# Order of PSUM bank seeding against first products, gate loads issued ahead of their sums, and a wider constant tile

A Trainium2 kernel in Tile, reviewed for correctness before it was run.

## The reference

~~~python
import jax, jax.numpy as jnp
from jax import lax
import numpy as np
D_MODEL = 2048
BATCH = 1
SEQ = 256
DEPTH = 1
N_MIXERS = 2
EXPAND = 2
BRANCH_WIDTH = EXPAND * D_MODEL
SC_WIDTH = 3
LRU_CONV_WIDTH = 4
LRU_HEAD_DIM = 256
LRU_HEADS = BRANCH_WIDTH // LRU_HEAD_DIM
RGLRU_C = 8.0
N_CONV_LAYERS = (DEPTH + 1) // N_MIXERS
N_LRU_LAYERS = DEPTH // N_MIXERS
EPS = 1e-6
kernel_name = "hybrid_shortconv_rglru_adaln"
def rmsnorm(x, g):
    xf = x.astype(jnp.float32)
    y = xf * lax.rsqrt(jnp.mean(xf * xf, axis=-1, keepdims=True) + EPS)
    return (y * g.astype(jnp.float32)).astype(x.dtype)
def adaln(h, c, w, b):
    mod = jnp.einsum('bd,df->bf', jax.nn.silu(c), w) + b
    shift, scale, gate = jnp.split(mod, 3, axis=-1)
    h = h * (1.0 + scale[:, None, :]) + shift[:, None, :]
    return h, gate
def causal_depthwise_conv(u, w):
    width, e = w.shape
    rhs = w[:, None, :].astype(u.dtype)
    return lax.conv_general_dilated(
        u, rhs, window_strides=(1,), padding=[(width - 1, 0)],
        dimension_numbers=('NWC', 'WIO', 'NWC'), feature_group_count=e)
def short_conv_mixer(h, w_in, conv_w, w_out):
    proj = jnp.einsum('bsd,de->bse', h, w_in)
    b_gate, c_gate, v, g = jnp.split(proj, 4, axis=-1)
    u = causal_depthwise_conv(c_gate * v, conv_w)
    y = b_gate * u * jax.nn.silu(g)
    return jnp.einsum('bse,ed->bsd', y, w_out)
def _linear_recurrence_combine(left, right):
    a_l, b_l = left
    a_r, b_r = right
    return a_l * a_r, a_r * b_l + b_r
def rglru_mixer(h, w_in, conv_w, conv_b, w_a, b_a, w_x, b_x, lam, w_out):
    proj = jnp.einsum('bsd,de->bse', h, w_in)
    v, g = jnp.split(proj, 2, axis=-1)
    v = causal_depthwise_conv(v, conv_w) + conv_b
    bsz, seq, e = v.shape
    n_heads, head_dim = w_a.shape[0], w_a.shape[1]
    vh = v.reshape(bsz, seq, n_heads, head_dim)
    r = jax.nn.sigmoid(jnp.einsum('bshi,hij->bshj', vh, w_a) + b_a).reshape(bsz, seq, e)
    i = jax.nn.sigmoid(jnp.einsum('bshi,hij->bshj', vh, w_x) + b_x).reshape(bsz, seq, e)
    log_a = -RGLRU_C * r.astype(jnp.float32) * jax.nn.softplus(-lam.astype(jnp.float32))
    a = jnp.exp(log_a)
    norm_mult = jnp.sqrt(-jnp.expm1(2.0 * log_a))
    b = norm_mult * (i * v).astype(jnp.float32)
    _, hs = lax.associative_scan(_linear_recurrence_combine, (a, b), axis=1)
    y = hs.astype(h.dtype) * jax.nn.silu(g)
    return jnp.einsum('bse,ed->bsd', y, w_out)
def setup_inputs(seed: int = 0) -> dict:
    key = jax.random.key(seed)
    ks = jax.random.split(key, 24)
    D, E, H, Dh = D_MODEL, BRANCH_WIDTH, LRU_HEADS, LRU_HEAD_DIM
    nA, nB = N_CONV_LAYERS, N_LRU_LAYERS
    f32 = jnp.float32
    n = lambda k, shape, s: jax.random.normal(k, shape, f32) * s
    x = jax.random.normal(ks[0], (BATCH, SEQ, D), f32)
    c = jax.random.normal(ks[1], (BATCH, D), f32)
    norm_g = 1.0 + n(ks[2], (DEPTH, D), 0.02)
    ada_w = n(ks[3], (DEPTH, D, 3 * D), 0.5 * D ** -0.5)
    ada_b = n(ks[4], (DEPTH, 3 * D), 0.02)
    sc_w_in = n(ks[5], (nA, D, 4 * E), D ** -0.5)
    sc_conv_w = n(ks[6], (nA, SC_WIDTH, E), SC_WIDTH ** -0.5)
    sc_w_out = n(ks[7], (nA, E, D), E ** -0.5)
    lru_w_in = n(ks[8], (nB, D, 2 * E), D ** -0.5)
    lru_conv_w = n(ks[9], (nB, LRU_CONV_WIDTH, E), LRU_CONV_WIDTH ** -0.5)
    lru_conv_b = n(ks[10], (nB, E), 0.02)
    lru_w_a = n(ks[11], (nB, H, Dh, Dh), Dh ** -0.5)
    lru_b_a = n(ks[12], (nB, H, Dh), 0.02)
    lru_w_x = n(ks[13], (nB, H, Dh, Dh), Dh ** -0.5)
    lru_b_x = n(ks[14], (nB, H, Dh), 0.02)
    a_pow_c = jax.random.uniform(ks[15], (nB, E), f32, minval=0.9, maxval=0.999)
    a0 = a_pow_c ** (1.0 / RGLRU_C)
    lru_lambda = jnp.log(a0) - jnp.log1p(-a0)
    lru_w_out = n(ks[16], (nB, E, D), E ** -0.5)
    final_g = 1.0 + n(ks[17], (D,), 0.02)
    return {
        "x": x, "c": c, "norm_g": norm_g, "ada_w": ada_w, "ada_b": ada_b,
        "sc_w_in": sc_w_in, "sc_conv_w": sc_conv_w, "sc_w_out": sc_w_out,
        "lru_w_in": lru_w_in, "lru_conv_w": lru_conv_w, "lru_conv_b": lru_conv_b,
        "lru_w_a": lru_w_a, "lru_b_a": lru_b_a, "lru_w_x": lru_w_x, "lru_b_x": lru_b_x,
        "lru_lambda": lru_lambda, "lru_w_out": lru_w_out, "final_g": final_g,
    }
def reference(x, c, norm_g, ada_w, ada_b, sc_w_in, sc_conv_w, sc_w_out,
              lru_w_in, lru_conv_w, lru_conv_b, lru_w_a, lru_b_a, lru_w_x, lru_b_x,
              lru_lambda, lru_w_out, final_g):
    for layer in range(DEPTH):
        j = layer // N_MIXERS
        h = rmsnorm(x, norm_g[layer])
        h, gate = adaln(h, c, ada_w[layer], ada_b[layer])
        if layer % N_MIXERS == 0:
            y = short_conv_mixer(h, sc_w_in[j], sc_conv_w[j], sc_w_out[j])
        else:
            y = rglru_mixer(h, lru_w_in[j], lru_conv_w[j], lru_conv_b[j],
                            lru_w_a[j], lru_b_a[j], lru_w_x[j], lru_b_x[j],
                            lru_lambda[j], lru_w_out[j])
        x = x + gate[:, None, :] * y
    return rmsnorm(x, final_g)
_drawn_inputs = setup_inputs
def setup_inputs(seed=0):
    import zlib
    import numpy as np
    out = dict(_drawn_inputs(seed))
    spreads = {}
    factors = {'norm_g': 5.944, 'ada_b': 2.767, 'final_g': 2.829}
    for name, (base, spread) in spreads.items():
        noise = np.random.default_rng([zlib.crc32(name.encode()), seed]).standard_normal(out[name].shape)
        drawn = base * np.exp(spread * noise) if base else spread * noise
        out[name] = __import__('jax').numpy.asarray(drawn.astype(out[name].dtype))
    for name, factor in factors.items():
        out[name] = (out[name] * factor).astype(out[name].dtype)
    return out
~~~

## The kernel before

This version passed the check below.

~~~python
from contextlib import ExitStack, contextmanager
import concourse.bass as bass
import concourse.tile as tile
from concourse import mybir
from concourse._compat import with_exitstack
from concourse.masks import make_identity
F32 = mybir.dt.float32
F32R = mybir.dt.float32r
AF = mybir.ActivationFunctionType
ALU = mybir.AluOpType
P = 128
D = 2048
E = 4096
T = 256
KT = D // P
NCT = E // P
TT = T // P
EPS = 1e-6
CT = 4
NCH = 4
NS = CT * NCH
ADA = [2] * 8
QUARTERS = (1, 2, 3, 0)
SLOT = 2048
ASLOT = 1024
NSLOT = KT // CT + 4 * NCH
LOAD = 0.19
ALOAD = 1.55
PRODUCTS = 0.343
VBLOCK = 0.143
VPIECE = 1.5
VSUM = 1.22
SBLOCK = 0.119
SCOPY = 1.03
SSEED = 2.05
WLAG = 6.0
ALAG = 9.0
WAHEAD = 14.0
AAHEAD = 6.0
RAW0 = 22.9
FIRST = 24.0
ISSUE_US = 2.0
TURN_US = 1.0
EARLY_US = 2.0
CONV_AT = 44
LOAD_US = 2.65
PIECE_US = 1.47
PRODUCT_US = 0.1133
HI_US = 1.9
LO_US = 2.28
SUM_US = 1.5
STALL_US = 0.4
AHEAD_US = 3.0
ADD_US = 1.22
COPY_US = 1.03
TOTAL_US = 1.9
FEATURE_US = 0.5
SHARE = 1.5
PACE = (0, 0, 1, 1, 2, 2, 2, 2, 2, 1)
def plan():
    steps, ready = [], [0.0] * ADA[0]
    done = {}
    pieces = [(sum(ADA[:g]), nk, i) for g, nk in enumerate(ADA) if g for i in range(4 * nk)]
    load, pe, dve, act = 0.0, 4.0, 0.0, 0.0
    burst = SLOT // P
    credit = 0.0
    def ada():
        nonlocal load, dve
        piece = pieces.pop(0)
        load = max(load, dve - AAHEAD) + ALOAD
        dve = max(dve, load + 2.0) + VPIECE
        if piece[2] == 4 * piece[1] - 1:
            ready.extend([dve + ALAG] * piece[1])
        return piece
    def products(n, need):
        nonlocal load, pe, dve, act, credit
        between = []
        load = max(load, pe - WAHEAD)
        pe = max(pe, need, load + min(n, burst) * LOAD + WLAG) + n * PRODUCTS
        for s0 in range(0, n, burst):
            sn = min(burst, n - s0)
            load += sn * LOAD
            act = max(act, load + 2.0) + sn * SBLOCK
            dve = max(dve, load + 2.0) + sn * VBLOCK
            credit += SHARE * sn / burst
            between.append([])
            while pieces and credit >= 1.0:
                credit -= 1.0
                between[-1].append(ada())
        return between
    order = [((ch, ch + 1), q) for ch in range(0, NCH, 2) for q in QUARTERS]
    new = [((0,), QUARTERS[0]), ((1,), QUARTERS[0])] + order[1:]
    while new or any(k < KT for k in done.values()):
        before = []
        hi = sum(r <= pe for r in ready)
        if new:
            p = new.pop(0)
            k0 = done[p] = 0
            if p not in order:
                del done[p]
                done[order[0]] = hi
        else:
            old = [p for p in order if done[p] < KT]
            p = old[0] if hi == KT else min(old, key=lambda p: done[p])
            k0 = done[p]
            while hi == k0:
                while len(ready) == hi:
                    before.append(ada())
                    credit -= 1.0
                pe = max(pe, ready[hi])
                hi = sum(r <= pe for r in ready)
        between = products((hi - k0) * CT * len(p[0]), ready[hi - 1])
        hows = []
        for _ in p[0]:
            seed = k0 > 0 and act < dve
            if k0 == 0:
                act += SCOPY
            elif seed:
                act += SSEED
            else:
                dve += VSUM
            hows.append(seed)
        steps.append((before, *p, k0, hi, hows, between))
        if p in order:
            done[p] = hi
    blocks = [b for step in steps for b in step[-1]][: len(PACE)]
    some = [piece for b in blocks for piece in b]
    for b, n in zip(blocks, PACE):
        b[:], some = some[:n], some[n:]
    blocks[-1].extend(some)
    return steps
@with_exitstack
def short_conv_layer(ctx: ExitStack, tc: tile.TileContext, x, c, norm_g, ada_w, ada_b, w_in, conv_w, w_out, final_g, out):
    nc = tc.nc
    PSUM = bass.MemoryType.PSUM
    line = ctx.enter_context(tc.tile_pool(name="line", bufs=1, side="right"))
    line.tile([P, 56], F32, tag="line", name="line")
    const = ctx.enter_context(tc.tile_pool(name="const", bufs=1))
    const.tile([P, 32], F32, tag="line0", name="line0")
    adap = ctx.enter_context(tc.tile_pool(name="adap", bufs=2))
    wpool = ctx.enter_context(tc.tile_pool(name="wpool", bufs=2))
    psum = ctx.enter_context(tc.tile_pool(name="psum", bufs=3, space=PSUM))
    hpool = ctx.enter_context(tc.tile_pool(name="hpool", bufs=1, side="right"))
    line2 = ctx.enter_context(tc.tile_pool(name="line2", bufs=1, side="right"))
    line2.tile([P, 48], F32, tag="line2", name="line2")
    slots = ctx.enter_context(tc.tile_pool(name="slots", bufs=NSLOT, side="right"))
    def slot(shape, name, dtype=F32):
        return slots.tile(shape, dtype, tag="slot", name=name)
    def raw_tile(name):
        return wpool.tile([P, SLOT], F32, tag="raw", name=name, bufs=3)
    after = mybir.DependencyInfo(mybir.DependencyClass.NoSync, mybir.DependencyReason.DATA)
    @contextmanager
    def in_order():
        traced = nc.cur_bb.bb.instructions
        n = len(traced)
        yield
        last = {}
        for ins in list(traced[n:]):
            if ins.engine in last:
                tc.add_manual_dep(ins, last[ins.engine], after, reason="in order")
            last[ins.engine] = ins.name
        ended.update(last)
    @contextmanager
    def behind(last, advance=False):
        traced = nc.cur_bb.bb.instructions
        n = len(traced)
        yield
        for ins in list(traced[n:]):
            if ins.engine in last:
                tc.add_manual_dep(ins, last[ins.engine], after, reason="behind")
        if advance:
            last.update((ins.engine, ins.name) for ins in list(traced[n:]) if ins.engine in last)
    @contextmanager
    def later(n):
        now = tc.cur_priority
        tc.cur_priority = now + n
        yield
        tc.cur_priority = now
    def first_load(raw, k):
        col = QUARTERS[0] * E
        nc.sync.dma_start(raw[:, k * CT * P : (k + 1) * CT * P], w_in[0, k * P : (k + 1) * P, col : col + CT * P])
    ended = {}
    pinned = ctx.enter_context(ExitStack())
    pinned.enter_context(in_order())
    rows1 = const.tile([80, P], F32, tag="rows1", name="rows1")
    rows2 = const.tile([96, P], F32, tag="rows2", name="rows2")
    HX = D // 2
    GIVE = 300
    IDLE = (2, 2, 3, 2, 2, 2, 1, 1)
    xt = [[slot([P, HX], f"x{t}{dh}") for dh in range(2)] for t in range(TT)]
    for t in range(TT):
        for dh in range(2):
            nc.sync.dma_start(xt[t][dh], x[t * P : (t + 1) * P, dh * HX : (dh + 1) * HX])
    nc.scalar.dma_start(rows1[64:80, :], c.rearrange("o (k p) -> (o k) p", p=P))
    adas = ada_w[0].rearrange("(k p) (s f) -> p k s f", p=P, s=3)
    NK0 = ADA[0]
    first_ada = []
    for n in range(KT // 4):
        at = wpool.tile([P, SLOT], F32, tag=("lo", "hi")[n % 2], name="at0", bufs=3)
        at = at.rearrange("p (k s f) -> p k s f", k=4, s=2)
        if n == 0:
            wpool.tile([P, 32], F32, tag="line3", name="line3", bufs=1)
        for j, kk in ((0, 2), (2, 2)) if n < 3 else ((0, 2), (2, 1), (3, 1)):
            for s in range(2):
                nc.sync.dma_start(at[:, j : j + kk, s, :], adas[:, 4 * n + j : 4 * n + j + kk, s, 0 : NK0 * P])
        first_ada.extend(at[:, i] for i in range(4))
    raw0 = slot([P, NK0 * CT * P], "raw0")
    for k in range(NK0):
        first_load(raw0, k)
    ident = const.tile([P, P], F32, tag="ident", name="ident")
    make_identity(nc, ident)
    nc.gpsimd.dma_start(rows1[0:16, :], norm_g.rearrange("o (k p) -> (o k) p", p=P))
    nc.gpsimd.dma_start(rows1[16:48, :], ada_b[0:1, 0 : 2 * D].rearrange("o (k p) -> (o k) p", p=P))
    ones_e = const.tile([P, P], F32R, tag="ones", name="ones")
    ones = ones_e.bitcast(F32)
    nc.vector.memset(ones, 1.0)
    eps_t = const.tile([P, 1], F32, tag="eps", name="eps_t")
    nc.vector.memset(eps_t, EPS)
    vec = const.tile([P, 48], F32, tag="vec", name="vec")
    cw = const.tile([P, 96], F32, tag="cw", name="cw")
    silu_c = const.tile([P, KT], F32, tag="silu", name="silu_c")
    def turn(rows, lo, n, dst):
        tp = psum.tile([P, 512], F32, tag="sm", name="tp_v", bufs=2)[:, : n - lo]
        nc.tensor.transpose(tp, rows[lo:n, :], ident[lo:n, lo:n])
        if dst is not None:
            nc.vector.tensor_copy(dst, tp)
        return tp
    turned = [psum.tile([P, CT, T], F32, tag="mm", name="tp_x") for _ in range(3)]
    ones_r = slot([P, 2 * T], "ones_r", F32R)
    nc.vector.memset(ones_r.bitcast(F32), 1.0)
    def idle(n, where):
        for _ in range(IDLE[n]):
            both = ones_r.bitcast(F32) if n < 3 else ones_r
            nc.tensor.matmul(where[:, 0:2, :], both[:, 0:P], both, start=True, stop=True, skip_group_check=True)
    warm = const.tile([P, 1], F32, tag="warm", name="warm")
    silu = nc.scalar.activation(silu_c, turn(rows1, 64, 80, None), AF.Silu)
    root = nc.scalar.activation(warm, eps_t, AF.Sqrt)
    tc.add_manual_dep(root.ins, silu.ins.name, after, reason="one change of table")
    idle(0, turned[2])
    tp_v = turn(rows1, 0, 48, None)
    gT = vec[:, 0:16]
    b_shift = vec[:, 16:32]
    b_scale1 = vec[:, 32:48]
    b_both = vec[:, 16:48].rearrange("p (s k) -> p s k", s=2)
    sh_sc = const.tile([P, KT // 2, 2], F32, tag="shsc", name="sh_sc")
    idle(1, turned[2])
    idle(2, turned[2])
    ssq = const.tile([P, 2, TT], F32, tag="ssq", name="ssq")
    rstd = const.tile([P, TT], F32, tag="rstd", name="rstd")
    junk = hpool.tile([P, TT, HX], F32, tag="big", name="junk")
    for t in range(TT):
        for dh in range(2):
            if t == 0:
                sq = nc.scalar.activation(junk[:, t], xt[t][dh], AF.Square, accum_out=ssq[:, dh, t : t + 1])
                tc.add_manual_dep(sq.ins, root.ins.name, after, reason="one change of table")
            else:
                nc.vector.scalar_tensor_tensor(
                    out=junk[:, t], in0=xt[t][dh], scalar=1.0, in1=xt[t][dh], op0=ALU.mult, op1=ALU.mult,
                    accum_out=ssq[:, dh, t : t + 1],
                )
    nc.scalar.copy(vec, tp_v)
    nc.vector.tensor_tensor(out=rstd, in0=ssq[:, 0, :], in1=ssq[:, 1, :], op=ALU.add)
    nc.scalar.activation(rstd, rstd, AF.Sqrt, bias=eps_t, scale=1.0 / D)
    nc.vector.reciprocal(rstd, rstd)
    hT = hpool.tile([P, KT, 2 * T], F32R, tag="big", name="hT")
    hh_ = hT[:, :, 0:T]
    hl_ = hT[:, :, T : 2 * T]
    xs = [slot([P, CT, T], f"xs{j}") for j in range(KT // CT)]
    def scaled_x(j):
        c = slice(j % 2 * CT * P, (j % 2 + 1) * CT * P)
        for t in range(TT):
            xp = xt[t][j // 2][:, c]
            nc.scalar.activation(xp, xp, AF.Copy, scale=rstd[:, t : t + 1])
    def turn_x(tp, j):
        for i in range(CT):
            c = slice((j % 2 * CT + i) * P, (j % 2 * CT + i + 1) * P)
            for t in range(TT):
                nc.tensor.transpose(tp[:, i, t * P : (t + 1) * P], xt[t][j // 2][:, c], ident)
    shift = const.tile([P, KT], F32, tag="shift", name="shift")
    scale = const.tile([P, KT], F32, tag="scale", name="scale")
    def modulate(k0, nk, sums):
        ks = slice(k0, k0 + nk)
        if nk == 1:
            nc.vector.tensor_scalar(
                out=scale[:, ks], in0=sums[1], scalar1=b_scale1[:, ks], scalar2=gT[:, ks], op0=ALU.add, op1=ALU.mult
            )
            nc.scalar.activation(shift[:, ks], sums[0], AF.Identity, bias=b_shift[:, ks])
        else:
            nc.vector.tensor_tensor(out=scale[:, ks], in0=sums[1], in1=b_scale1[:, ks], op=ALU.add)
            nc.vector.tensor_tensor(out=scale[:, ks], in0=scale[:, ks], in1=gT[:, ks], op=ALU.mult)
            nc.vector.tensor_tensor(out=shift[:, ks], in0=sums[0], in1=b_shift[:, ks], op=ALU.add)
        for k in range(k0, k0 + nk):
            features(k, scale[:, k : k + 1], shift[:, k : k + 1])
    def features(k, sc, sh):
        hf = xs[k // CT][:, k % CT, :]
        nc.scalar.activation(hh_[:, k], hf, AF.Identity, bias=sh, scale=sc)
        nc.vector.tensor_scalar(out=hf, in0=hf, scalar1=sc, scalar2=sh, op0=ALU.mult, op1=ALU.add)
        nc.vector.tensor_tensor(out=hl_[:, k], in0=hf, in1=hh_[:, k].bitcast(F32), op=ALU.subtract)
    def split(raw, n, lo_tag="lo"):
        hi = wpool.tile([P, SLOT], F32R, tag="hi", name="hi", bufs=3)
        lo = wpool.tile([P, SLOT], F32R, tag=lo_tag, name="lo", bufs=3)
        nc.scalar.copy(hi[:, :n], raw[:, :n])
        nc.vector.tensor_tensor(out=lo[:, :n], in0=raw[:, :n], in1=hi[:, :n].bitcast(F32), op=ALU.subtract)
        return hi, lo
    ON_PE = (7, 11, 13, 15)
    sums0 = [psum.tile([P, 2, 2 * P], F32, tag="sm", name="sum0", bufs=2)[:, :, 0:P] for _ in range(NK0)]
    gv0 = adap.tile([P, 2, 2 * P], F32, tag="gv", name="gv0")[:, :, 0 : NK0 * P]
    def sum0(k, f, rows, cols):
        for s in range(2):
            nc.tensor.matmul(
                sums0[f][:, s, :], rows[:, s, f * P : (f + 1) * P], cols,
                start=k == ON_PE[0] and s == 0, stop=k is None, skip_group_check=True,
            )
    def sum_of(n, f):
        k = ON_PE[n]
        sum0(k, f, first_ada[k], silu_c[:, k : k + 1].to_broadcast([P, P]))
    def sum0_of(n):
        for f in range(NK0):
            sum_of(n, f)
    for k in range(KT):
        c_k = silu_c[:, k : k + 1]
        if k == 0:
            nc.vector.tensor_scalar_mul(gv0, first_ada[k], c_k)
        elif k not in ON_PE:
            nc.vector.scalar_tensor_tensor(out=gv0, in0=first_ada[k], scalar=c_k, in1=gv0, op0=ALU.mult, op1=ALU.add)
    nc.vector.tensor_scalar_add(b_scale1, b_scale1, 1.0)
    scaled_x(0)
    scaled_x(1)
    turn_x(turned[0], 0)
    nc.scalar.copy(xs[0], turned[0])
    scaled_x(2)
    turn_x(turned[1], 1)
    idle(3, turned[2])
    sum0_of(0)
    scaled_x(3)
    nc.scalar.copy(xs[1], turned[1])
    turn_x(turned[2], 2)
    nc.scalar.copy(xs[2], turned[2])
    turned.append(psum.tile([P, CT, T], F32, tag="mm", name="tp_x"))
    idle(4, turned[3])
    turn_x(turned[3], 3)
    nc.scalar.copy(xs[3], turned[3])
    for k in range(NK0):
        nc.scalar.activation(xs[0][:, k, :], xs[0][:, k, :], AF.Copy, scale=gT[:, k : k + 1])
    tp_idle = psum.tile([P, CT, T], F32, tag="mm", name="tp_idle")
    sum0_of(1)
    idle(5, tp_idle)
    sum0_of(2)
    idle(6, tp_idle)
    for f in range(NK0):
        sum_of(3, f)
        sum0(None, f, gv0, ones)
    idle(7, tp_idle)
    hi0 = wpool.tile([P, SLOT], F32R, tag="hi", name="hi", bufs=3)
    lo0 = wpool.tile([P, SLOT], F32R, tag="lo", name="lo", bufs=3)
    w = CT * P
    for k in range(NK0):
        nc.vector.tensor_tensor(out=sh_sc[:, k], in0=sums0[k][:, :, 0], in1=b_both[:, :, k], op=ALU.add)
    for k in range(NK0):
        c = slice(k * w, (k + 1) * w)
        nc.scalar.copy(hi0[:, c], raw0[:, c])
        nc.vector.tensor_tensor(out=lo0[:, c], in0=raw0[:, c], in1=hi0[:, c].bitcast(F32), op=ALU.subtract)
        features(k, sh_sc[:, k, 1:2], sh_sc[:, k, 0:1])
    def taps(ct, u, cv):
        for i in range(2):
            nc.vector.scalar_tensor_tensor(
                out=u[:, 1 + i : T], in0=cv[:, 0 : T - 1 - i], scalar=cw[:, 32 - 32 * i + ct : 33 - 32 * i + ct],
                in1=u[:, 1 + i : T], op0=ALU.mult, op1=ALU.add,
            )
    def conv(ct, u, cv):
        nc.scalar.activation(u, cv, AF.Copy, scale=cw[:, 64 + ct : 65 + ct])
        taps(ct, u, cv)
    def split_y(dst, y):
        nc.scalar.copy(dst[:, :, 0, :], y)
        nc.vector.tensor_tensor(out=dst[:, :, 1, :], in0=y, in1=dst[:, :, 0, :].bitcast(F32), op=ALU.subtract)
    acc = {}
    sums = {}
    def ada_load(k0, nk, piece):
        w = nk * P
        kk = ASLOT // (2 * w)
        j = piece * kk
        at = adap.tile([P, ASLOT], F32, tag="at", name="at", bufs=4)
        at4 = at.rearrange("p (k s f) -> p k s f", k=kk, s=2)
        for s in range(2):
            nc.sync.dma_start(at4[:, :, s, :], adas[:, j : j + kk, s, k0 * P : k0 * P + w])
        return at4
    def ada_sums(k0, nk, piece, at4):
        if piece == 0:
            sums[k0] = adap.tile([P, 2, 2 * P], F32, tag="gv", name="gv")
        gv = sums[k0][:, :, 0 : nk * P]
        kk = ASLOT // (2 * nk * P)
        for i in range(kk):
            k = piece * kk + i
            c_k = silu_c[:, k : k + 1]
            if k == 0:
                nc.vector.tensor_scalar_mul(gv, at4[:, i], c_k)
            else:
                nc.vector.scalar_tensor_tensor(out=gv, in0=at4[:, i], scalar=c_k, in1=gv, op0=ALU.mult, op1=ALU.add)
    def ada_turn(k0, nk):
        tp = psum.tile([P, 4, P], F32, tag="sm", name="tp_g", bufs=2)
        gv = sums[k0][:, :, 0 : nk * P]
        for o in range(2 * nk):
            nc.tensor.transpose(tp[:, o, :], gv[:, o // nk, (o % nk) * P : (o % nk + 1) * P], ident)
        return tp
    def ada_total(nk, tp):
        gs = const.tile([P, 4], F32, tag="gs", name="gs", bufs=2)
        for o in range(2 * nk):
            nc.scalar.activation(tp[:, o, :], tp[:, o, :], AF.Copy, accum_out=gs[:, o : o + 1])
        return gs[:, 0:nk], gs[:, nk : 2 * nk]
    opener = [None]
    def product(dst, hi, lo, k, i, begins, left, ends):
        w, h = ((hi, hh_), (hi, hl_), (lo, hh_))[i]
        mm = last_mm[0] = nc.tensor.matmul(dst, w, h[:, k], start=begins and left, stop=ends, skip_group_check=True)
        if begins and left:
            opener[0] = mm
        elif begins:
            tc.add_manual_dep(mm.ins, opener[0].ins.name, after, reason="the bank's flags are cleared first")
    def chunk_products(bank, hi, lo, o0, k, k0, k1, seed=False, late=False):
        begins = k == k0 and not seed
        terms = [(m, i) for i in (0, 2, 1) for m in range(CT)] if late else [(m, i) for m in range(CT) for i in range(3)]
        for m, i in terms:
            o = slice(o0 + m * P, o0 + (m + 1) * P)
            product(bank[:, m, :], hi[:, o], lo[:, o], k, i, begins and i == 0, m % 2 == 0, k == k1 - 1 and (m, i) == terms[-1])
    last_mm = [None]
    def opening_products(bank, hi, lo, w, o0, s0, sk, k1):
        terms = [(i, m, t) for ts in ((0, 1), (2,)) for i in range(sk) for m in range(CT) for t in ts]
        for i, m, t in terms:
            o = slice(i * w + o0 + m * P, i * w + o0 + (m + 1) * P)
            k = s0 + i
            product(
                bank[:, m, :], hi[:, o], lo[:, o], k, t, k == 0 and t == 0, m % 2 == 0,
                k == k1 - 1 and (i, m, t) == terms[-1],
            )
    def keep(ch, q, k0, bank, seed=False):
        if k0 == 0 or seed:
            if k0 == 0:
                acc[ch, q] = slot([P, CT, T], f"acc{ch}{q}")
            nc.scalar.copy(acc[ch, q], bank)
        else:
            nc.vector.tensor_tensor(out=acc[ch, q], in0=bank, in1=acc[ch, q], op=ALU.add)
    flat = []
    for n, (before, chs, q, k0, k1, seeds, between) in enumerate(plan()):
        assert not before
        w = len(chs) * CT * P
        for s0, some in zip(range(k0, k1, SLOT // w), between):
            flat.append((n, chs, q, k0, k1, seeds, w, s0, min(SLOT // w, k1 - s0), some))
    N = len(flat)
    todo = [item for b, block in enumerate(flat) for item in [("w", b)] + [("a", p) for p in block[-1]]][1:]
    raws, parted = {}, {0: (hi0, lo0)}
    waiting, turning, totals, whole_sums, scaled = [], [], [], [], []
    banks = {}
    clock = dict(dma=RAW0, pe=FIRST, dve=RAW0 - ISSUE_US, act=FIRST)
    ready = [NK0]
    ys = []
    mixing = []
    whole = [0] * NCH
    def spend(engine, us, since=0.0):
        clock[engine] = max(clock[engine], since) + us
        return clock[engine]
    last_load = [None]
    def issue():
        while todo:
            free = [i for i, (kind, item) in enumerate(todo) if not held(kind, item)]
            if not free or free[0] and todo[free[0]][0] == "a":
                return
            kind, item = todo.pop(free[0])
            if kind == "w":
                _, chs, q, _, _, _, w, s0, sk, _ = flat[item]
                n = sk * w
                col = q * E + chs[0] * CT * P
                raws[item] = raw_tile("raw_s")
                last_load[0] = nc.sync.dma_start(
                    raws[item][:, :n].rearrange("p (k f) -> p k f", k=sk),
                    w_in[0, s0 * P : (s0 + sk) * P, col : col + w].rearrange("(k p) f -> p k f", p=P),
                )
                raws[item, "at"] = spend("dma", LOAD_US * n / SLOT, clock["dve"] + ISSUE_US)
            else:
                at4 = ada_load(*item)
                waiting.append((item, at4, spend("dma", PIECE_US, clock["dve"] + ISSUE_US)))
    def held(kind, item):
        return item > 3 and item - 3 not in parted if kind == "w" else len(waiting) == 4
    def high(b):
        _, _, _, _, _, _, w, _, sk, _ = flat[b]
        n = sk * w
        while b not in raws:
            sum_one()
        hi = wpool.tile([P, SLOT], F32R, tag="hi", name="hi", bufs=3)
        nc.scalar.copy(hi[:, :n], raws[b][:, :n])
        spend("act", HI_US * n / SLOT, raws.pop((b, "at")))
        return hi, n, clock["act"]
    def low(b, hi, n, at):
        lo = wpool.tile([P, SLOT], F32R, tag="lo", name="lo", bufs=3)
        nc.vector.tensor_tensor(out=lo[:, :n], in0=raws.pop(b)[:, :n], in1=hi[:, :n].bitcast(F32), op=ALU.subtract)
        parted[b] = hi, lo
        spend("dve", LO_US * n / SLOT, at)
        issue()
    def sum_one():
        (k0, nk, piece), at4, at = waiting.pop(0)
        ada_sums(k0, nk, piece, at4)
        spend("dve", SUM_US, at)
        if piece == 4 * nk - 1:
            turning.append((k0, nk, clock["dve"]))
        issue()
    def sum_some(end, stall):
        while waiting and waiting[0][2] <= clock["dve"] + stall and max(clock["dve"], waiting[0][2]) + SUM_US <= end:
            sum_one()
    def turn_sums(by):
        while turning and turning[0][2] <= by:
            k0, nk, _ = turning.pop(0)
            totals.append((k0, nk, ada_turn(k0, nk)))
    def total_sums():
        while totals:
            k0, nk, tp = totals.pop(0)
            whole_sums.append((k0, nk, ada_total(nk, tp)))
            spend("act", TOTAL_US, clock["pe"])
    def all_scales():
        while whole_sums:
            k0, nk, (sums_shift, sums_scale) = whole_sums.pop(0)
            ks = slice(k0, k0 + nk)
            nc.vector.tensor_tensor(out=scale[:, ks], in0=sums_scale, in1=b_scale1[:, ks], op=ALU.add)
            nc.vector.tensor_tensor(out=scale[:, ks], in0=scale[:, ks], in1=gT[:, ks], op=ALU.mult)
            nc.vector.tensor_tensor(out=shift[:, ks], in0=sums_shift, in1=b_shift[:, ks], op=ALU.add)
            spend("dve", STALL_US)
            scaled.append((k0, nk))
    def all_features():
        while scaled:
            k0, nk = scaled.pop(0)
            for k in range(k0, k0 + nk):
                features(k, scale[:, k : k + 1], shift[:, k : k + 1])
            ready[0] = k0 + nk
            spend("act", nk * FEATURE_US)
            spend("dve", 2 * nk * FEATURE_US)
    def get_ready(k):
        while ready[0] < k:
            while not turning and not totals and not whole_sums and not scaled:
                issue()
                sum_one()
            turn_sums(clock["dve"])
            total_sums()
            all_scales()
            all_features()
    passes = {block[0]: block for block in flat}
    def open_bank(n, j):
        _, chs, q, _, _, seeds, _, _, _, _ = passes[n]
        banks[n, j] = psum.tile([P, CT, T], F32, tag="mm", name="mm_s")
        if seeds[j]:
            nc.scalar.copy(banks[n, j], acc[chs[j], q])
            spend("act", COPY_US)
    def close_bank(n, j):
        _, chs, q, k0, k1, seeds, _, _, _, _ = passes[n]
        ch = chs[j]
        keep(ch, q, k0, banks[n, j], seeds[j])
        spend(*(("act", COPY_US) if k0 == 0 or seeds[j] else ("dve", ADD_US)), clock["pe"])
        whole[ch] += k1 == KT
        if k1 == KT and whole[ch] == 4:
            for h in range(0, CT, 2):
                mixing.extend(mixed(ch, h))
    def mixed(ch, h):
        cq, vq, gq, bq = (acc[ch, q][:, h : h + 2, :] for q in QUARTERS)
        cts = [(j, ch * CT + h + j) for j in range(2)]
        def taken():
            nc.vector.tensor_tensor(out=cq, in0=cq, in1=vq, op=ALU.mult)
            nc.scalar.activation(gq, gq, AF.Silu)
            for j, ct in cts:
                nc.scalar.activation(vq[:, j, :], cq[:, j, :], AF.Copy, scale=cw[:, 64 + ct : 65 + ct])
        def turned():
            for j, ct in cts:
                taps(ct, vq[:, j, :], cq[:, j, :])
            nc.vector.tensor_tensor(out=gq, in0=gq, in1=bq, op=ALU.mult)
            nc.vector.tensor_tensor(out=vq, in0=vq, in1=gq, op=ALU.mult)
            ys.append(slot([P, 2, 2, T], f"y{len(ys)}", F32R))
            nc.scalar.copy(ys[-1][:, :, 0, :], vq)
        def low():
            nc.vector.tensor_tensor(out=ys[-1][:, :, 1, :], in0=vq, in1=ys[-1][:, :, 0, :].bitcast(F32), op=ALU.subtract)
        return [(SUM_US / 2, taken), (2 * SUM_US, turned), (SUM_US / 2, low)]
    def mix_some(end):
        while mixing and clock["dve"] + mixing[0][0] <= end:
            us, do = mixing.pop(0)
            do()
            spend("dve", us)
    issue()
    clock["dve"] = FIRST
    low(1, *high(1))
    open_bank(0, 0)
    ended_pass = None
    for b, (n, chs, q, k0, k1, seeds, w, s0, sk, _) in enumerate(flat):
        us = sk * len(chs) * CT * 3 * PRODUCT_US
        begin, end = clock["pe"], clock["pe"] + us
        last = s0 + sk == k1
        for e in ("dve", "act"):
            clock[e] = max(clock[e], begin)
        early = b + 2 < N and raws.get((b + 2, "at"), begin) > begin - EARLY_US
        for closing in (early, not early):
            if closing:
                if ended_pass is not None:
                    close_bank(ended_pass, len(passes[ended_pass][1]) - 1)
                    ended_pass = None
            else:
                nxt = b + 2 < N and high(b + 2)
        if nxt:
            sum_some(nxt[2] + STALL_US, HI_US)
            all_scales()
            low(b + 2, *nxt)
        all_features()
        get_ready(s0 + sk)
        if last and n + 1 in passes:
            open_bank(n + 1, 0)
            if len(chs) == 1 and len(passes[n + 1][1]) == 2:
                open_bank(n + 1, 1)
        adds = last and len(chs) == 2 and k0 > 0 and not seeds[0]
        sum_some(end + AHEAD_US, STALL_US)
        mix_some(end + AHEAD_US)
        hi, lo = parted.pop(b)
        parted[b] = None
        for j in range(len(chs)):
            bank = banks[n, j]
            if b == 0:
                for k in range(NK0):
                    chunk_products(bank, hi, lo, k * w, k, k0, k1, late=True)
            elif k0 == 0:
                opening_products(bank, hi, lo, w, j * CT * P, s0, sk, k1)
            else:
                for i in range(sk):
                    chunk_products(bank, hi, lo, i * w + j * CT * P, s0 + i, k0, k1, seeds[j])
            if j == 0:
                clock["pe"] = begin + us / len(chs)
                turn_sums(clock["pe"] - TURN_US)
                if last and len(chs) == 2:
                    close_bank(n, 0)
                    if n + 1 in passes:
                        open_bank(n + 1, 1)
                total_sums()
        clock["pe"] = end
        if last:
            ended_pass = n
        if ready[0] == KT:
            pinned.close()
        if b == CONV_AT:
            nc.sync.dma_start(rows2[:, :], conv_w.rearrange("w (k p) -> (w k) p", p=P))
            turn(rows2, 0, 96, cw)
    close_bank(ended_pass, len(passes[ended_pass][1]) - 1)
    for us, do in mixing:
        do()
    ys.extend(slot([P, 2, 2, T], f"y{j}", F32R) for j in range(len(ys), NCT // 2))
    gates = [slot([P, 2, 512], f"gate{j}") for j in range(2)]
    zs = [slot([P, 2, 2, T], f"z{j}") for j in range(2)]
    for j in range(2):
        nc.sync.dma_start(
            gates[j].rearrange("p a f -> p (a f)"),
            ada_b[0:1, 2 * D + j * 1024 : 2 * D + (j + 1) * 1024].partition_broadcast(P),
        )
    def gate(dc):
        return gates[dc // 2][:, dc % 2, :]
    gate_todo = [(dc, j) for dc in range(4) for j in range(0, KT, 2)]
    gacc = [None]
    def gate_piece():
        if not gate_todo:
            return
        dc, j = gate_todo.pop(0)
        at = adap.tile([P, ASLOT], F32, tag="at", name="at_g", bufs=4)
        at3 = at.rearrange("p (k f) -> p k f", k=2)
        with later(GIVE):
            gate_sums(dc, j, at3)
    def gate_sums(dc, j, at3):
        at = nc.sync.dma_start(at3, adas[:, j : j + 2, 2, dc * 512 : (dc + 1) * 512])
        tc.add_manual_dep(at.ins, last_load[0].ins.name, after, reason="behind the first stage's loads")
        if j == 0:
            gacc[0] = adap.tile([P, 512], F32, tag="gv", name="gacc")
        ga = gacc[0]
        for i in range(2):
            s = silu_c[:, j + i : j + i + 1]
            if j + i == 0:
                nc.vector.tensor_scalar_mul(ga, at3[:, i, :], s)
            else:
                nc.vector.scalar_tensor_tensor(out=ga, in0=at3[:, i, :], scalar=s, in1=ga, op0=ALU.mult, op1=ALU.add)
        if j + 2 == KT:
            ps = psum.tile([P, 512], F32, tag="sm", name="ps_gate", bufs=2)
            parts = adap.tile([P, 2, 512], F32R, tag="at", name="gate_s", bufs=4)
            nc.scalar.copy(parts[:, 0], ga)
            nc.vector.tensor_tensor(out=parts[:, 1], in0=ga, in1=parts[:, 0].bitcast(F32), op=ALU.subtract)
            for i in range(2):
                nc.tensor.matmul(ps, ones_e, parts[:, i], start=i == 0, stop=i == 1)
            nc.vector.tensor_tensor(out=gate(dc), in0=ps, in1=gate(dc), op=ALU.add)
    KP = 8
    n_piece = 0
    for ct in range(NS, NCT, 2):
        for q in QUARTERS:
            bank = psum.tile([P, CT, T], F32, tag="mm", name="mm_b")[:, 0:2]
            col = q * E + ct * P
            for kp in range(0, KT, KP):
                raw = raw_tile("raw")
                nc.sync.dma_start(
                    raw.rearrange("p (k f) -> p k f", k=KP),
                    w_in[0, kp * P : (kp + KP) * P, col : col + 2 * P].rearrange("(k p) f -> p k f", p=P),
                )
                hi, lo = split(raw, SLOT)
                for m in range(2):
                    for i in range(KP):
                        k = kp + i
                        o = slice((i * 2 + m) * P, (i * 2 + m + 1) * P)
                        for j in range(3):
                            product(bank[:, m, :], hi[:, o], lo[:, o], k, j, k == 0 and j == 0, m == 0, k == KT - 1 and j == 2)
                n_piece += 1
                if n_piece % 2 == 0:
                    gate_piece()
            z = zs[q // 2][:, q % 2]
            if q == 1:
                nc.scalar.copy(z, bank)
                zc = z
            elif q == 2:
                nc.vector.tensor_tensor(out=zc, in0=bank, in1=zc, op=ALU.mult)
                for j in range(2):
                    conv(ct + j, z[:, j, :], zc[:, j, :])
                u = z
            elif q == 3:
                nc.scalar.activation(z, bank, AF.Silu)
                nc.vector.tensor_tensor(out=u, in0=u, in1=z, op=ALU.mult)
            else:
                nc.vector.tensor_tensor(out=u, in0=bank, in1=u, op=ALU.mult)
                split_y(ys[ct // 2], u)
    while gate_todo:
        gate_piece()
    big = hpool.tile([P, 4, D], F32, tag="big", name="big")
    fg = big[:, 2, :]
    for t in range(TT):
        nc.sync.dma_start(big[:, t, :], x[t * P : (t + 1) * P, :])
    nc.sync.dma_start(fg, final_g.rearrange("(o d) -> o d", o=1).partition_broadcast(P))
    fsq = const.tile([P, TT, 4], F32, tag="fsq", name="fsq")
    EP = 4
    LATE = 3
    def out_mm(po, t, ep, hi, lo):
        for i in range(EP):
            ct = ep * EP + i
            y = ys[ct // 2][:, ct % 2]
            yh = y[:, 0, t * P : (t + 1) * P]
            yl = y[:, 1, t * P : (t + 1) * P]
            o = slice(i * 512, (i + 1) * 512)
            opens = ct == 0 and dc < 3
            nc.tensor.matmul(po, yh, hi[:, o], start=opens, stop=False, skip_group_check=True)
            nc.tensor.matmul(po, yh, lo[:, o], start=False, stop=False, skip_group_check=True)
            nc.tensor.matmul(po, yl, hi[:, o], start=False, stop=ct == NCT - 1, skip_group_check=True)
    part_sum = const.tile([P, TT], F32, tag="part_sum", name="part_sum")
    def finish(t):
        fs = const.tile([P, 1], F32, tag="fs", name="fs", bufs=2)
        r = big[:, t]
        pr = big[:, 3, 1024 + t * 512 : 1536 + t * 512]
        nc.scalar.activation(pr, po[t], AF.Square, scale=D**-0.5, accum_out=fsq[:, t, 3:4])
        nc.scalar.activation(fs, fsq[:, t, 3:4], AF.Sqrt, bias=part_sum[:, t : t + 1])
        nc.vector.reciprocal(fs, fs)
        nc.scalar.activation(r[:, 512:1024], r[:, 512:1024], AF.Copy, scale=fs)
        nc.vector.tensor_scalar_mul(r[:, 0:512], r[:, 0:512], fs)
        nc.sync.dma_start(out[t * P : (t + 1) * P, 0:1024], r[:, 0:1024])
        nc.scalar.activation(r[:, 1024:1536], r[:, 1024:1536], AF.Copy, scale=fs)
        nc.vector.scalar_tensor_tensor(
            out=r[:, 1536:D], in0=po[t], scalar=fs, in1=fg[:, 1536:D], op0=ALU.mult, op1=ALU.mult
        )
        nc.sync.dma_start(out[t * P : (t + 1) * P, 1024:D], r[:, 1024:D])
    for dc in range(4):
        dcs = slice(dc * 512, (dc + 1) * 512)
        both = [psum.tile([P, TT, 512], F32, tag="mm", name="mm_o") for _ in range(1 + (dc == 3))]
        po = [both[-t][:, t] for t in range(TT)]
        n_ep = NCT // EP
        late = []
        if dc == 3:
            for t in range(TT):
                nc.scalar.copy(po[t], big[:, t, dcs])
        for ep in range(n_ep):
            first = dc == 0 and ep == 0
            raw = wpool.tile([P, SLOT], F32, tag="raw" if first else "lo", name="raw_o", bufs=3)
            nc.sync.dma_start(
                raw.rearrange("p (k f) -> p k f", k=EP),
                w_out[0, ep * EP * P : (ep + 1) * EP * P, dcs].rearrange("(k p) f -> p k f", p=P),
            )
            if dc == 3:
                raw3 = raw.rearrange("p (k f) -> p k f", k=EP)
                nc.vector.tensor_tensor(
                    out=raw3, in0=raw3, in1=gate(dc).unsqueeze(1).to_broadcast([P, EP, 512]), op=ALU.mult
                )
            hi, lo = split(raw, SLOT, "raw")
            out_mm(po[0], 0, ep, hi, lo)
            if dc == 3 and ep >= n_ep - LATE:
                late.append((ep, hi, lo))
            else:
                out_mm(po[1], 1, ep, hi, lo)
        def gated(t, bank, c0, n):
            cs = slice(dc * 512 + c0, dc * 512 + c0 + n)
            r = big[:, t, cs]
            p0 = (dc % 2) * 1024 + t * 512 + c0
            pr = big[:, 3, p0 : p0 + n]
            nc.vector.tensor_tensor(out=pr, in0=bank, in1=gate(dc)[:, c0 : c0 + n], op=ALU.mult)
            nc.vector.tensor_tensor(out=r, in0=r, in1=pr, op=ALU.add)
            nc.scalar.activation(pr, r, AF.Square, scale=D**-0.5, accum_out=fsq[:, t, dc : dc + 1])
            nc.vector.tensor_tensor(out=r, in0=r, in1=fg[:, cs], op=ALU.mult)
            if dc == 2:
                ps = part_sum[:, t : t + 1]
                nc.vector.reduce_sum(ps, fsq[:, t, 0:3], axis=mybir.AxisListType.X)
                nc.vector.tensor_scalar_add(ps, ps, EPS)
        if dc == 3:
            finish(0)
        else:
            gated(0, po[0], 0, 512)
        for ep, hi, lo in late:
            out_mm(po[1], 1, ep, hi, lo)
        if dc == 3:
            finish(1)
        else:
            gated(1, po[1], 0, 512)
_INS = ["x", "c", "norm_g", "ada_w", "ada_b", "sc_w_in", "sc_conv_w", "sc_w_out", "final_g"]
def kernel(**inputs):
    import numpy as _np
    import concourse.bacc as _bacc
    from concourse.bass_utils import run_bass_kernel_spmd as _run
    nc = _bacc.Bacc("TRN2", target_bir_lowering=False, num_devices=1)
    arrays, args = {}, []
    for name in _INS:
        a = _np.ascontiguousarray(inputs[name])
        if name in ("x", "sc_conv_w"):
            a = a.reshape(a.shape[1:])
        arrays[f"in_{name}_dram"] = a
        args.append(nc.dram_tensor(f"in_{name}_dram", a.shape, mybir.dt.from_np(a.dtype), kind="ExternalInput").ap())
    args.append(nc.dram_tensor("out_0_dram", (T, D), F32, kind="ExternalOutput").ap())
    with tile.TileContext(nc, schedule_with_timeline_sim=True) as tc:
        short_conv_layer(tc, *args)
    r = _run(nc, [arrays], core_ids=[0])
    return r.results[0]["out_0_dram"].reshape(1, T, D)
~~~

## The change

The first stage sometimes opens a bank that gets no seed and then traces a seed copy for a later bank. A scheduling edge now places that seed after the first product of the earlier bank, so the three bank slots are taken in the order in which they were opened. In the second stage each gate load is issued one piece ahead, behind that piece's weight load. Its sums follow on the next piece, behind that piece's low-part subtraction. The `vec` tile grows from 48 to 64 columns, which shifts the addresses of the tiles after it.

~~~diff
--- before.py
+++ after.py
@@ -215,9 +215,9 @@
     ones = ones_e.bitcast(F32)
     nc.vector.memset(ones, 1.0)
     eps_t = const.tile([P, 1], F32, tag="eps", name="eps_t")
     nc.vector.memset(eps_t, EPS)
-    vec = const.tile([P, 48], F32, tag="vec", name="vec")
+    vec = const.tile([P, 64], F32, tag="vec", name="vec")
     cw = const.tile([P, 96], F32, tag="cw", name="cw")
     silu_c = const.tile([P, KT], F32, tag="silu", name="silu_c")
     def turn(rows, lo, n, dst):
         tp = psum.tile([P, 512], F32, tag="sm", name="tp_v", bufs=2)[:, : n - lo]
@@ -257,9 +257,9 @@
                 nc.vector.scalar_tensor_tensor(
                     out=junk[:, t], in0=xt[t][dh], scalar=1.0, in1=xt[t][dh], op0=ALU.mult, op1=ALU.mult,
                     accum_out=ssq[:, dh, t : t + 1],
                 )
-    nc.scalar.copy(vec, tp_v)
+    nc.scalar.copy(vec[:, 0:48], tp_v)
     nc.vector.tensor_tensor(out=rstd, in0=ssq[:, 0, :], in1=ssq[:, 1, :], op=ALU.add)
     nc.scalar.activation(rstd, rstd, AF.Sqrt, bias=eps_t, scale=1.0 / D)
     nc.vector.reciprocal(rstd, rstd)
     hT = hpool.tile([P, KT, 2 * T], F32R, tag="big", name="hT")
@@ -299,10 +299,13 @@
     def split(raw, n, lo_tag="lo"):
         hi = wpool.tile([P, SLOT], F32R, tag="hi", name="hi", bufs=3)
         lo = wpool.tile([P, SLOT], F32R, tag=lo_tag, name="lo", bufs=3)
         nc.scalar.copy(hi[:, :n], raw[:, :n])
-        nc.vector.tensor_tensor(out=lo[:, :n], in0=raw[:, :n], in1=hi[:, :n].bitcast(F32), op=ALU.subtract)
+        last_low[0] = nc.vector.tensor_tensor(
+            out=lo[:, :n], in0=raw[:, :n], in1=hi[:, :n].bitcast(F32), op=ALU.subtract
+        )
         return hi, lo
+    last_low = [None]
     ON_PE = (7, 11, 13, 15)
     sums0 = [psum.tile([P, 2, 2 * P], F32, tag="sm", name="sum0", bufs=2)[:, :, 0:P] for _ in range(NK0)]
     gv0 = adap.tile([P, 2, 2 * P], F32, tag="gv", name="gv0")[:, :, 0 : NK0 * P]
     def sum0(k, f, rows, cols):
@@ -407,8 +410,9 @@
         for o in range(2 * nk):
             nc.scalar.activation(tp[:, o, :], tp[:, o, :], AF.Copy, accum_out=gs[:, o : o + 1])
         return gs[:, 0:nk], gs[:, nk : 2 * nk]
     opener = [None]
+    unopened = {}
     def product(dst, hi, lo, k, i, begins, left, ends):
         w, h = ((hi, hh_), (hi, hl_), (lo, hh_))[i]
         mm = last_mm[0] = nc.tensor.matmul(dst, w, h[:, k], start=begins and left, stop=ends, skip_group_check=True)
         if begins and left:
@@ -543,10 +547,14 @@
     def open_bank(n, j):
         _, chs, q, _, _, seeds, _, _, _, _ = passes[n]
         banks[n, j] = psum.tile([P, CT, T], F32, tag="mm", name="mm_s")
         if seeds[j]:
-            nc.scalar.copy(banks[n, j], acc[chs[j], q])
+            seed = nc.scalar.copy(banks[n, j], acc[chs[j], q])
             spend("act", COPY_US)
+            for held_seeds in unopened.values():
+                held_seeds.append(seed)
+        else:
+            unopened[n, j] = []
     def close_bank(n, j):
         _, chs, q, k0, k1, seeds, _, _, _, _ = passes[n]
         ch = chs[j]
         keep(ch, q, k0, banks[n, j], seeds[j])
@@ -613,16 +621,20 @@
         hi, lo = parted.pop(b)
         parted[b] = None
         for j in range(len(chs)):
             bank = banks[n, j]
+            traced = nc.cur_bb.bb.instructions
+            n_traced = len(traced)
             if b == 0:
                 for k in range(NK0):
                     chunk_products(bank, hi, lo, k * w, k, k0, k1, late=True)
             elif k0 == 0:
                 opening_products(bank, hi, lo, w, j * CT * P, s0, sk, k1)
             else:
                 for i in range(sk):
                     chunk_products(bank, hi, lo, i * w + j * CT * P, s0 + i, k0, k1, seeds[j])
+            for seed in unopened.pop((n, j), []):
+                tc.add_manual_dep(seed.ins, traced[n_traced].name, after, reason="banks are taken in turn")
             if j == 0:
                 clock["pe"] = begin + us / len(chs)
                 turn_sums(clock["pe"] - TURN_US)
                 if last and len(chs) == 2:
@@ -651,20 +663,30 @@
         )
     def gate(dc):
         return gates[dc // 2][:, dc % 2, :]
     gate_todo = [(dc, j) for dc in range(4) for j in range(0, KT, 2)]
+    gate_held = []
     gacc = [None]
     def gate_piece():
         if not gate_todo:
             return
         dc, j = gate_todo.pop(0)
         at = adap.tile([P, ASLOT], F32, tag="at", name="at_g", bufs=4)
         at3 = at.rearrange("p (k f) -> p k f", k=2)
+        load = nc.sync.dma_start(at3, adas[:, j : j + 2, 2, dc * 512 : (dc + 1) * 512])
+        tc.add_manual_dep(load.ins, last_load[0].ins.name, after, reason="behind this piece's load")
+        gate_held.append((dc, j, at3))
+    def gate_sums():
+        if not gate_held:
+            return
+        traced = nc.cur_bb.bb.instructions
+        n = len(traced)
         with later(GIVE):
-            gate_sums(dc, j, at3)
-    def gate_sums(dc, j, at3):
-        at = nc.sync.dma_start(at3, adas[:, j : j + 2, 2, dc * 512 : (dc + 1) * 512])
-        tc.add_manual_dep(at.ins, last_load[0].ins.name, after, reason="behind the first stage's loads")
+            gate_summed(*gate_held.pop(0))
+        for ins in list(traced[n:]):
+            if ins.engine == last_low[0].ins.engine:
+                tc.add_manual_dep(ins, last_low[0].ins.name, after, reason="behind the low part of the next piece")
+    def gate_summed(dc, j, at3):
         if j == 0:
             gacc[0] = adap.tile([P, 512], F32, tag="gv", name="gacc")
         ga = gacc[0]
         for i in range(2):
@@ -688,9 +710,9 @@
             bank = psum.tile([P, CT, T], F32, tag="mm", name="mm_b")[:, 0:2]
             col = q * E + ct * P
             for kp in range(0, KT, KP):
                 raw = raw_tile("raw")
-                nc.sync.dma_start(
+                last_load[0] = nc.sync.dma_start(
                     raw.rearrange("p (k f) -> p k f", k=KP),
                     w_in[0, kp * P : (kp + KP) * P, col : col + 2 * P].rearrange("(k p) f -> p k f", p=P),
                 )
                 hi, lo = split(raw, SLOT)
@@ -700,10 +722,12 @@
                         o = slice((i * 2 + m) * P, (i * 2 + m + 1) * P)
                         for j in range(3):
                             product(bank[:, m, :], hi[:, o], lo[:, o], k, j, k == 0 and j == 0, m == 0, k == KT - 1 and j == 2)
                 n_piece += 1
-                if n_piece % 2 == 0:
+                if n_piece % 2:
                     gate_piece()
+                else:
+                    gate_sums()
             z = zs[q // 2][:, q % 2]
             if q == 1:
                 nc.scalar.copy(z, bank)
                 zc = z
@@ -717,10 +741,9 @@
                 nc.vector.tensor_tensor(out=u, in0=u, in1=z, op=ALU.mult)
             else:
                 nc.vector.tensor_tensor(out=u, in0=bank, in1=u, op=ALU.mult)
                 split_y(ys[ct // 2], u)
-    while gate_todo:
-        gate_piece()
+    assert not gate_todo and not gate_held
     big = hpool.tile([P, 4, D], F32, tag="big", name="big")
     fg = big[:, 2, :]
     for t in range(TT):
         nc.sync.dma_start(big[:, t, :], x[t * P : (t + 1) * P, :])
~~~

## The check

The check is the build for the chip, then a run in the instruction-level simulator with its race detector on. The run must end, and the outputs must be finite and agree with the reference within bounds. The ways it can end:

A. it passes
B. a data race: two accesses to the same memory (SBUF, PSUM or DRAM) that nothing orders, a PSUM bank conflict among them
C. a semaphore race: a wait that different increments can meet, or an increment or clear that is not ordered with a wait and can change what the wait sees
D. deadlock or hang: instructions wait on each other for ever, whether the build finds the cycle, the simulator stops, or the run times out
E. NaN or inf turns up in an output or on the way
F. wrong values: finite, but they differ from the reference by more than the check allows
G. a read of memory that was never written or still holds another tile's data, or an access out of bounds
H. the build refuses the kernel: no space, an operand or instruction that the hardware rules do not allow, or a check of the builder such as low-precision accumulation
I. the chip stops the program with an error

## The review, before the run

**Seed edges (least trusted).** `tc.add_manual_dep(seed.ins, traced[n_traced].name, ...)` makes an ACT copy wait in the schedule for a PE matmul that is traced later.

Working through `plan()` by hand, no pass comes out as [unseeded, seeded]. Inversions arise only where a one-block pass has seeds [True, False]. Counting passes from 1, these are pass 11 (k 2–4), pass 26 (k 14–16) and pass 27 (k 14–16). That gives four edges: both seeds of pass 12, and the first seed of passes 27 and 28.

Cycle check at pass 11, where `in_order` still pins each engine:
- The ACT trace is: close of (10,1), `high`, features, seed (12,0), close of (11,0), seed (12,1), `total_sums`.
- The first product of (11,1) needs hi/lo made two blocks earlier. It also needs features traced by `get_ready(s0 + sk)`, which runs before `open_bank(n + 1, 0)`.
- It needs nothing that ACT does after seed (12,0), so the pinned order closes no cycle.
- Slots: `mm` has three. (11,0) and (11,1) hold two, and seed (12,0) takes the third, freed by the closes of pass 10. Seed (12,1) takes the slot of (11,0), whose close precedes it on ACT.

The remaining doubt is the order of first writes within tag `mm`. In code order the seeds of pass 12 are written before (11,1), and the edges demand the reverse. If Tile holds that code order as a strict dependency, the edges make a cycle and the build reports a deadlock. If the order follows priority among ready work, the edges simply change it. No line in the kernel settles this.

**Synchronisation.** The new edges are `NoSync`, so they order the schedule and replace no data or slot-release wait. No new race was found.

**Written bits.** Seeded banks are accumulated with `start=False`, so every column's bit must already be set. The Trainium skill's PSUM page says ACT writes leave the bits alone. Before pass 10 all three slots have carried product passes that write every column, so a different slot assignment remains safe.

**Bookkeeping.** Every `unopened[n, j]` is popped at that bank's first block. Single-channel passes open j=1 only when the next pass has two channels. `traced[n_traced]` exists because products were just traced. It uses the same live instruction list as `in_order`.

**Gate pieces.** The loop has 8 `ct` × 4 quarters × 2 `kp` = 64 pieces. The 32 odd ones load and the 32 even ones sum; `gate_todo` has 4 × 8 = 32 items. `gate_held` never exceeds one entry, and both lists are empty at the assert. Order is first in, first out, so `gacc` starts at j=0 and finishes at `j + 2 == KT`.

**Gate buffers.** Tag `at` has four slots for loads plus `parts`; `gv` has two. Four loads may run ahead, but the sums release them, and `parts` waits only for earlier sums. The edges to `last_load` and `last_low` point backwards on one engine, and with the slots released by earlier work they close no cycle here.

**`vec`.** Only columns 0:48 are written by `vec[:, 0:48]`. `gT`, `b_shift`, `b_scale1` and `b_both` read only those columns, so nothing unwritten is read.

**SBUF space.** With 32-byte padding, bytes per partition are:

| Tiles | Bytes |
|---|---|
| `const` | 3392 |
| `adap` | 20480 |
| `wpool` | 73856 |
| `hpool` | 32768 |
| `slots` | 81920 |
| `line` + `line2` | 416 |
| Total | 212832 |

The Trainium skill's SBUF page leaves about 208 KiB, which is 212992. The margin is about 160 bytes before any builder constants, so it is tight but appears to fit.

**Numerics.** The arithmetic and its operand order are unchanged.

Chances: A 0.53, B 0.02, C 0.01, D 0.34, E 0.01, F 0.02, G 0.01, H 0.05, I 0.01.

Forecast: A.

## The result

The version deadlocked.

~~~text
DeadlockException: Deadlock detected!
Tile big_8186 (needed by I-8187, InstDMACopy from kernel.py::749) is waiting for a slot of tag 'big' (without tag= or offset=, a tile's tag is its name) of pool 'hpool' (bufs=1); all of that tag's slots are held by hT_164.
Tile raw_s_1069 (needed by I-1070, InstDMACopy from kernel.py::476) is waiting for a slot of tag 'raw' of pool 'wpool' (bufs=3); all of that tag's slots are held by raw_s_1004, raw_s_863, raw_s_935.
If the tiles on a line above must be live at the same time, raise bufs= for their tag or give some of them another tag.
  line 845, in kernel: with tile.TileContext(nc, schedule_with_timeline_sim=True) as tc:
~~~

## The repair

A later version passed the same check. Against the failing version:

~~~diff
--- before.py
+++ after.py
@@ -633,7 +633,7 @@
                 for i in range(sk):
                     chunk_products(bank, hi, lo, i * w + j * CT * P, s0 + i, k0, k1, seeds[j])
             for seed in unopened.pop((n, j), []):
-                tc.add_manual_dep(seed.ins, traced[n_traced].name, after, reason="banks are taken in turn")
+                pass
             if j == 0:
                 clock["pe"] = begin + us / len(chs)
                 turn_sums(clock["pe"] - TURN_US)
~~~

## Why

**The lines.** `open_bank` appends a seed copy to the list of every bank that is opened without a seed and not yet multiplied: `held_seeds.append(seed)`. After that bank's products are traced, the list becomes edges: `tc.add_manual_dep(seed.ins, traced[n_traced].name, after, ...)`. Each such seed is therefore traced before the product it must now follow.

Both instructions are first writes of tiles with tag `mm`. Tile lets tiles of one tag be first written in the order in which the code writes them. So the product must follow the seed by tag order, and the seed must follow the product by the edge. Every edge this loop can add closes a cycle of two.

**At least one edge exists.** Stepping through `plan()`, with passes numbered from zero as in `n`:
- At pass 10, `act` is 60.594 and `dve` 62.478, so the first seed is True. `act` then becomes 62.644, so the second is False.
- At pass 11, `act` is 65.184 and then 67.234, against `dve` 68.986, so both are True.

Passes 0 to 7 have one block each, pass 8 has two, and pass 10 is block 11. The code order there is:
1. In block 10, `open_bank(10, 1)` leaves `unopened[10, 1]` empty.
2. In block 11, `high(13)` and `low(13)` are traced, and `issue()` loads item 16.
3. `open_bank(11, 0)` traces a seed.
4. The products of bank (10, 0) follow, then its close.
5. `open_bank(11, 1)` traces a second seed.
6. The products of (10, 1) follow, and both seeds get the edge.

**How the message arises.** `in_order()` pins each engine to its trace order. ACT stops at the seed of (11, 0), and PE stops before the first product of (10, 1).

ACT's `high(14)` is traced one block later, so it cannot run, and `low(14)` lacks its `hi`. Raw items 14, 15 and 16 keep the three `raw` slots. The load of item 17, later in code, waits for item 14's slot. That matches the line with three `raw_s` holders and a fourth waiting; the printed numbers were not counted out to items.

`hT` is first written early in the code and read by the stopped products. `big` comes later and needs that single slot for the reload of `x`. Both printed lines are consequences. No `mm` tile is listed, which fits a cycle of order: the closes of pass 9's two banks precede the seed on ACT and can free two `mm` slots.

**The repair.** Replacing the `add_manual_dep` line with `pass` removes every seed edge and nothing else, and that version passed. It cures the cycle by returning to the code's own order of first writes, which the earlier passing version had. It also gives up the order the edges were meant to impose. The `unopened` bookkeeping and `traced` lines are now dead code.

The 64-column `vec`, the early gate loads, `gate_held`, `last_low` and their edges all remain in the passing version. They have nothing to do with the fault.

Keeping the intended order would mean tracing the seed copy after the first product of the earlier bank, so that code order and wish agree (not run). The seeds of later passes were not stepped through here, and no gain from the intended order is shown.

## On a chip

No harm on a chip is shown. The exception is raised at `with tile.TileContext(...)` while the kernel is built, so no program exists to run. The edges are `NoSync` orderings for the scheduler, and this rests on the tool message and the code.

## The review in hindsight

The review found the place, the pass and the cycle itself: "In code order the seeds of pass 12 are written before (11,1), and the edges demand the reverse." It gave D 0.34 but forecast A.

The step that went wrong is "If the order follows priority among ready work, the edges simply change it. No line in the kernel settles this." That left open a rule Tile has fixed: tiles of one tag are first written in code order, and only other ready work may be reordered. Under that rule the first quoted sentence is already the deadlock.

The slot walk had the same gap. "(11,0) and (11,1) hold two, and seed (12,0) takes the third" assumes (11,1) holds a slot before seed (12,0) is written. A slot is given at the first write, and for (11,1) that is a matmul traced after both seeds. The walk used the order the edges asked for as if it already held.

The code showed the contradiction without counting passes; that such an edge is added at all follows from the seeds that `plan()` gives. The list is filled between `unopened[n, j] = []` and `unopened.pop((n, j), [])`, before the bank's products are traced, so every edge points from an earlier first write to a later one of the same tag.

## What to carry to other kernels

When a scheduling edge is added between two instructions, check whether each is the first write of a tile of the same tag. If the edge makes the earlier-traced one wait for the later, it contradicts the order of first writes and the build deadlocks, even with slots free. To change which tile takes a slot first, change the order in which the code traces the writes. The tiles in the message may lie downstream of the cycle, so look for new edges that point forward in code order.
